# A change to a kernel

A Trainium2 kernel in raw Bass. Each change is traced through the code before it is run; then its result is given, and at the end why.

## The inputs

From the reference program:

~~~python
D_MODEL = 1024
BATCH = 1
SEQ = 256
DEPTH = 2
CTX_LEN = 256
GRID_W = 64
N_MOD = 9
D_FF = 2816
NORM_EPS = 1e-6
RWKV_HEAD = 64
D_RWKV = 3 * D_MODEL // 4
RWKV_HEADS = D_RWKV // RWKV_HEAD
DECAY_RANK = 64
ICLR_RANK = 64
GATE_RANK = 128
DECAY_SCALE = 0.606531
GN_EPS = 64e-5
D_FOURIER = D_MODEL // 4
FOURIER_GROUPS = 4
FOURIER_GROUP = D_FOURIER // FOURIER_GROUPS
D_A_IN = 3 * D_RWKV + DECAY_RANK + ICLR_RANK + GATE_RANK
D_EVEN_IN = D_A_IN + D_FOURIER
D_MIX_EVEN = D_RWKV + D_FOURIER
D_CONV = 3 * D_MODEL // 4
CONV_WIDTH = 31
POOL_WIDTHS = (2, 4, 8, 16)
D_POOL = D_MODEL // 4
POOL_GROUP = D_POOL // len(POOL_WIDTHS)
D_ODD_IN = 2 * D_CONV + D_POOL
D_MIX_ODD = D_CONV + D_POOL
DN_ALPHA = (2.0 * DEPTH) ** 0.25
DN_BETA = (8.0 * DEPTH) ** -0.25
LN_EPS = 1e-5
RG_WIDTH = D_MODEL
RG_BLOCKS = 16
RG_BLOCK = RG_WIDTH // RG_BLOCKS
CONV_W = 4
RG_C = 8.0
GLA_HEADS = 4
GLA_DK = (D_MODEL // 2) // GLA_HEADS
GLA_DV = D_MODEL // GLA_HEADS
GLA_RANK = 16
MLA_V = 128
def setup_inputs(seed=0):
    out = dict(first_inputs(seed))
    for name, value in second_inputs(seed + 1).items():
        if name != "x":
            out[name + "_2"] = value
    return out
def setup_inputs(seed=0):
    import zlib
    import numpy as np
    out = dict(_drawn_inputs(seed))
    spreads = {}
    factors = {'ctx': 3.627,
     'c_ctx': 5.616,
     'e_k_k': 6.907,
     'e_gn_w': 6.038,
     'e_gn_b': 8.0,
     'o_conv_b': 8.0,
     'o_cnorm_g': 4.989,
     'o_pool_scale': 3.985,
     'mod_b_2': 4.684,
     'conv_b_2': 8.0,
     'rg_ba_2': 31.733,
     'rg_bx_2': 8.0,
     'gla_wa2_2': 3.402,
     'gla_ba_2': 8.0,
     'gla_norm_g_2': 8.0,
     'q_norm_g_2': 8.0,
     'kv_norm_g_2': 8.0}
    for name, (base, spread) in spreads.items():
        noise = np.random.default_rng([zlib.crc32(name.encode()), seed]).standard_normal(out[name].shape)
        drawn = base * np.exp(spread * noise) if base else spread * noise
        out[name] = __import__('jax').numpy.asarray(drawn.astype(out[name].dtype))
    for name, factor in factors.items():
        out[name] = (out[name] * factor).astype(out[name].dtype)
    return out
~~~

## The kernel

This version passes the check below. Parts that the changes do not touch are left out, as marked.

~~~python
from contextlib import ExitStack
import numpy as np
import concourse.bass as bass
from concourse import mybir
ALU = mybir.AluOpType
ACT = mybir.ActivationFunctionType
AX = mybir.AxisListType
F32 = mybir.dt.float32
I32 = mybir.dt.int32
P = 128
D = 1024
DT = D // P
S = 256
FF = 2816
# ... lines 15 to 22 stand in the diff
ALPHA = 4.0 ** 0.25
TWO_PI = 2.0 * np.pi
VEC_LIST = [("c", 8), ("c_ctx", 8), ("c_2", 8), ("norm_g", 48), ("final_g", 8), ("ada_b", 144), ("mod_b_2", 144),
# ... lines 26 to 30 left out
VEC_AT = {}
_n = 0
for _name, _rows in VEC_LIST:
    VEC_AT[_name] = _n
# ... lines 35 to 42 stand in the diff
        nonlocal n
        full = np.zeros((P, a.shape[1]), np.float32)
        full[:a.shape[0]] = a
        parts.append(full)
        at[name] = (n, a.shape[1])
        n += a.shape[1]
# ... lines 49 to 65 left out
    up = [i[:, None] < i[None, :], i[:, None] > i[None, :]]
# ... lines 67 to 71 left out
        both = np.concatenate([pick(u) for u in up], 1)
# ... lines 73 to 93 left out
class Events:
    def __init__(self, names):
        self.names = names
        self.first = [0]
        for of in names:
            self.first.append(self.first[-1] + len(of))
    def after(self, chunk, name):
# ... lines 101 to 117 stand in the diff
def build(nc, t, out, table_at, stop=None):
    stop = STOP if stop is None else stop
    with ExitStack() as ctx:
        def sb(name, shape, dt=F32):
            return ctx.enter_context(nc.sbuf_tensor(name, shape, dt))
        def sem(name):
# ... lines 124 to 145 stand in the diff
            a = ARENA[:, first:first + n]
            names = "abcd"[:len(shape)]
            return a if len(shape) == 1 else a.rearrange(
                f"p ({' '.join(names)}) -> p {' '.join(names)}", **dict(zip(names, shape)))
        H = region(0, [FT, 2 * S])
        SQ = Y
        PIECES = 4
# ... lines 153 to 155 left out
        def vec(name, i, n=1):
            a = VEC_AT[name] + i
# ... lines 158 to 173 stand in the diff
        s_silu = sem("silu_ready")
        s_sq = sem("squares_ready")
        s_ns = sem("norm_sum_done")
# ... lines 177 to 193 stand in the diff
            sec["t1"] = sec["ends"][-1]
            count["w"] += PAIRS + 4
            count["t"] = sec["t1"]
            count["silu"] += FT
            plan.append(sec)
            return sec
# ... lines 200 to 209 left out
            return sec
# ... lines 211 to 220 stand in the diff
            a = wslot(c)[:, 0:2 * DT * 2 * P]
            return a.rearrange("p (g k n) -> p g k n", g=2, k=DT)
        def wide(c, kt, cols=2 * P):
# ... lines 224 to 247 left out
        YO = X[:, 1, 0:RT]
        MU = sb("MU", [P, 2, 20])
        OKA = sb("OKA", [P, RT])
        WC = sb("WC", [P, 2, RT, 2])
# ... lines 252 to 260 stand in the diff
        MD, ND, NO, IMD, M4I, N2I, ET2I = [unit(7 + i) for i in range(7)]
# ... lines 262 to 1117 left out
        def gla_plan():
# ... lines 1119 to 1131 left out
            count["t"] = m["sq"] + 2
            wo = t["even_w_out_2"][0].rearrange("(k p) n -> p k n", p=P)
# ... lines 1134 to 1140 stand in the diff
                        sp.dma_start(RGW[b * HD:(b + 1) * HD, g], src[b]).then_inc(s_gw, 16)
                sp.dma_start(WA2[0:16], t["gla_wa2_2"][0]).then_inc(s_gw, 16)
# ... lines 1143 to 1145 left out
        def gla_phases(layer):
# ... lines 1147 to 1151 left out
            def pe(pe, mm):
                pe.wait_ge(s_y, n_y)
# ... lines 1154 to 1420 left out
        MXS = sb("MXS", [P, 2, 6])
# ... lines 1422 to 1446 left out
        def mla_phases(layer):
# ... lines 1448 to 1574 left out
            def dve(dve, V, link):
# ... lines 1576 to 1640 left out
                    out_(h)
# ... lines 1642 to 1662 stand in the diff
            n[name] += PIECES if name == "y" else 1
            return n[name]
        def sum_squares(T, scale, e, centred=False):
            seqs = T // S
            for i in range(PIECES):
                ks = slice(DT // PIECES * i, DT // PIECES * (i + 1))
                add("squares", [X[:, s, ks] for s in range(seqs)], [SQ[:, ks, s * S:(s + 1) * S] for s in range(seqs)],
                    x_waits(ks.stop, n["x"] - PIECES + 1 + i if centred else None))
            add("sum", T, SQ, DT, [bump("sq") for i in range(PIECES)], n["rs"])
# ... lines 1672 to 1681 stand in the diff
        def feed(i, layer, k, w):
# ... lines 1683 to 1686 left out
        def deepnorm(at, then):
            add("xsum", [x_waits(k + 1) for k in range(DT)], n["rs"], bump("ns"))
# ... lines 1689 to 1694 stand in the diff
                add("gates", layer, 5, 1.0, False)
# ... lines 1696 to 1699 left out
                done_t[0] = mixers[name]["t1"]
# ... lines 1701 to 1722 stand in the diff
                return
            for layer in (2, 3):
                at = 24 * (layer - 2)
# ... lines 1726 to 1735 left out
        n_final = n["x"]
# ... lines 1737 to 1747 stand in the diff
            def load_gu(sec, j, u):
# ... lines 1749 to 1758 left out
            for sec in plan:
                if sec["w0"] > last_chunk:
                    continue
                if sec["kind"] == "ffn":
# ... lines 1763 to 1766 left out
                    with steps(sp, 2, PAIRS - 1, 2) as j:
                        for u in range(2):
                            sp.wait_ge(s_mm, j * per + (base + per * (u - 1)))
# ... lines 1770 to 1775 left out
                else:
                    if "first" in sec:
                        sec["first"](sp)
                    for j, (src, tiles) in enumerate(sec["chunks"]):
                        c = sec["w0"] + j
                        free(c)
                        kt, n = src.shape[1], src.shape[2]
                        ns = slice(0, n)
                        halves = [(slice(0, kt // 2), ns), (slice(kt // 2, kt), ns)] if kt > 1 else \
                            [(slice(0, 1), slice(0, n // 2)), (slice(0, 1), slice(n // 2, n))]
                        for ks, cs in halves:
# ... lines 1787 to 1826 stand in the diff
            def wait_bank(idx, dyn=None):
                if dyn is not None:
# ... lines 1829 to 1847 stand in the diff
                    for q in range(2):
                        for g in range(2):
                            idx = t0 + per * u + (2 * q + g if per == 4 else q)
                            bank = PS[idx % 4]
                            if per == 4 or g == 0:
                                wait_bank(idx, None if dyn is None else dyn * per)
                            o = bank[:, :] if per == 4 else bank[:, g * S:(g + 1) * S]
                            for k in range(DT):
                                if u == 0 and q == 0 and g == 0 and k % (DT // PIECES) == 0:
                                    pe.wait_ge(s_y, n_y - PIECES + 1 + k // (DT // PIECES))
                                last = mm(o, gate_up(c)[:, g, k, q * P:(q + 1) * P], Y[:, k, 0:T],
# ... lines 1859 to 1888 stand in the diff
                    for u in range(2):
# ... lines 1890 to 1898 left out
            def total(T, src, kt, n_sq, n_rs):
                if n_rs:
                    pe.wait_ge(s_rs, n_rs)
                for k in range(kt):
                    if k % (kt // len(n_sq)) == 0:
                        pe.wait_ge(s_sq, n_sq[k // (kt // len(n_sq))])
# ... lines 1905 to 1933 stand in the diff
                        for q, v in ph[1][k]:
# ... lines 1935 to 1937 left out
                elif ph[0] == "do":
                    if ph[1]:
# ... lines 1940 to 1956 stand in the diff
            link = Chain(act, s_act)
            def ffn(sec):
                T, t0, per, k0 = sec["T"], sec["t0"], sec["per"], sec["silu0"]
                def gate(f, u, dyn):
                    idx = t0 + (2 * u if per == 4 else u)
                    act.wait_ge(s_mm, idx + 1 if dyn is None else dyn * (per // 2) + (idx + 1))
                    back = t0 + (per // 2) * (u - 1)
                    if dyn is not None:
                        act.wait_ge(s_ev, dyn * (per // 2) + back)
                    elif back > 0:
                        act.wait_ge(s_ev, back)
                    bank = idx if dyn is None else idx + per
                    A(SIL[:, u % 2, 0:T], PS[bank % 4][:, 0:T], ACT.Silu).then_inc(s_silu, 1)
                gate(0, 0, None)
                gate(1, 1, None)
                with steps(act, 2, FT, 4) as f:
                    for u in range(4):
                        gate(f, u, f)
            def squares(src, dst, n_wait, kt=DT):
# ... lines 1976 to 1980 left out
            def root(T, scale, e, n, n_y, n_x):
                act.wait_ge(s_ns, n)
                if n_y:
                    act.wait_ge(s_y, n_y)
# ... lines 1985 to 2001 stand in the diff
                elif ph[0] == "mix":
                    mixers[ph[1]]["act"](act, A, link, ph)
        @block.vector
# ... lines 2005 to 2038 stand in the diff
                    if layer < 2:
                        link(V.tensor_scalar(HG[:, s, :], g, w, None, ALU.mult))
                    else:
# ... lines 2042 to 2125 stand in the diff
                link(V.reciprocal(RS[:, 0:S], RS[:, 0:S]))
                link(V.tensor_tensor(X[:, 0], X[:, 0], RS[:, 0:S].unsqueeze(1).to_broadcast([P, DT, S]), ALU.mult))
                for i in range(DT):
                    ins = V.tensor_scalar(X[:, 0, i], X[:, 0, i], g[:, i:i + 1], None, ALU.mult)
                ins.then_inc(s_xr, 1)
                dve.wait_ge(s_xr, n_x)
# ... lines 2132 to 2143 left out
            def center(n_ns, n_x):
# ... lines 2145 to 2147 left out
                for i in range(PIECES):
                    x = X[:, 0, kt * i:kt * (i + 1)]
                    V.tensor_tensor(x, x, RS[:, 0:S].unsqueeze(1).to_broadcast([P, kt, S]),
                                    ALU.subtract).then_inc(s_xr, 1)
                dve.wait_ge(s_xr, n_x)
            def layer_norm(n_rs, at, n_x, then, n_y):
                if then:
                    scale_of(*then)
                dve.wait_ge(s_rs, n_rs)
                link(V.reciprocal(RS[:, 0:S], RS[:, 0:S]))
                kt = DT // PIECES
                for i in range(0, DT, kt):
                    x = X[:, 0, i:i + kt]
                    link(V.tensor_tensor(x, x, RS[:, 0:S].unsqueeze(1).to_broadcast([P, kt, S]), ALU.mult))
# ... lines 2162 to 2168 stand in the diff
                        dve.wait_ge(s_xr, n_x)
                    if then:
# ... lines 2171 to 2191 stand in the diff
                    ffn(F[args[0]])
                elif kind == "do":
                    if ph[3]:
# ... lines 2195 to 2208 stand in the diff
def kernel(**inputs):
    import concourse.bacc as bacc
    from concourse.bass_utils import run_bass_kernel_spmd
# ... lines 2212 to 2224 stand in the diff
~~~

## The check

Each version is built for the chip and then run in the instruction-level simulator with its race detector on. The run must end, and the outputs must be finite and agree with the reference within bounds. A version can fail by a data race, a semaphore race, a deadlock, NaN or inf, wrong values, a read of memory that it has not written, or a refusal by the build. The simulator fills memory that was never written with NaN and refuses most reads of bytes that still belong to an earlier tile.

## Change 1, to the kernel above

~~~diff
--- before.py
+++ after.py
@@ -15,8 +15,11 @@
 FT = FF // P
 PAIRS = FT // 2
 NMOD = 9
-ADA_COLS = 512
-ADA_CHUNKS = NMOD * D // ADA_COLS
+MT = NMOD * D // P
+PRE = 4
+PRE_COLS = 512
+PRE_TILES = PRE * PRE_COLS // P
+GROUP = 4
 SLOT = FT * 2 * P
 HD = 64
 RT = 6
@@ -35,8 +38,9 @@
     _n += _rows
 VEC_ROWS = _n
 AR = 16384
-VEC_TILES = -(-VEC_ROWS // P)
-VEC_LOADS = sum((VEC_AT[_name] + _rows - 1) // P - VEC_AT[_name] // P + 1 for _name, _rows in VEC_LIST)
+ADA_GROUPS = [(0, tile) for tile in range(PRE_TILES, MT, GROUP)]
+ADA_GROUPS += [(layer, tile) for layer in range(1, 4) for tile in range(0, MT, GROUP)]
+LAYER_GROUPS = [sum(of <= layer for of, _ in ADA_GROUPS) for layer in range(4)]
 def constant_table():
     parts, at, n = [], {}, 0
     def add(name, a):
@@ -101,17 +105,11 @@
         return self.first[chunk] + self.names[chunk].index(name) + 1
 class Chain:
     def __init__(self, eng, sem):
-        self.eng, self.sem, self.n, self.extra = eng, sem, 0, None
+        self.eng, self.sem, self.n = eng, sem, 0
     def __call__(self, ins):
         self.n += 1
         ins.then_inc(self.sem, 1)
-        self.eng.wait_ge(self.sem, self.n if self.extra is None else self.extra + self.n)
-    def loop(self, i, per_step, steps, trips):
-        self.extra, self.start, self.body, self.trips = i * per_step, self.n, per_step * steps, trips
-    def end(self):
-        assert self.n - self.start == self.body, (self.n - self.start, self.body)
-        self.n = self.start + self.body * self.trips
-        self.extra = None
+        self.eng.wait_ge(self.sem, self.n)
 def steps(eng, first, end, step):
     return eng.Fori(first, end - step + 1, step)
 STOP = 99
@@ -124,22 +122,23 @@
             return ctx.enter_context(nc.semaphore(name))
         ncols = table_at["resident"][1]
         CT = sb("CT", [P, ncols])
-        VEC = sb("VEC", [P, VEC_TILES * P])
+        VEC = sb("VEC", [P, VEC_ROWS])
         X = sb("X", [P, 2, DT, S])
         Y = sb("Y", [P, DT, 2 * S])
         ARENA = sb("ARENA", [P, AR])
         W = [sb(f"W{i}", [P, SLOT]) for i in range(2)]
-        ADAW = sb("ADAW", [P, 2, DT, ADA_COLS])
-        ACC = sb("ACC", [P, 2, 2, ADA_COLS])
+        ADAW = sb("ADAW", [P, 2, GROUP, D])
+        CB = sb("CB", [P, 2, D])
+        JUNK = sb("JUNK", [P, D])
         SIL = sb("SIL", [P, 2, 2 * S])
         RS = sb("RS", [P, 2 * S])
         MOD = sb("MOD", [P, 5, NMOD * DT])
         GS = sb("GS", [P, 2, DT])
         HG = sb("HG", [P, 2, DT])
-        SC = sb("SC", [P, 3, DT])
+        SC = sb("SC", [P, 2, DT])
         PSF = ctx.enter_context(nc.psum_tensor("PS", [P, 8 * 512], F32))
         PS = [PSF[:, 512 * i:512 * (i + 1)] for i in range(8)]
-        ADA_PS, NORM_PS, MISC_PS = PS[4], PS[5], PS[6]
+        NORM_PS = PS[5]
         def region(first, shape):
             n = int(np.prod(shape))
             assert first + n <= AR, (first, shape)
@@ -158,16 +157,16 @@
             return VEC[:, a:a + n]
         ident, ones = tab("ident"), tab("ones")
         eps = {e: tab("eps")[:, k:k + 1] for k, e in enumerate(("rms", "gn", "ln", "rms2", "one", "zero", "halfpi"))}
-        s_vec = sem("vec_rows_loaded")
+        s_vec = sem("vectors_loaded")
         s_tab = sem("table_loaded")
-        s_x = sem("x_rows_loaded")
-        s_xT = sem("x_transposed")
-        s_xc = sem("x_copied")
+        s_x = sem("x_loaded")
+        s_cb = sem("c_rows_loaded")
+        s_c2 = sem("second_c_rows_loaded")
         s_sc = sem("silu_c_ready")
-        s_adaw = [sem(f"ada_weights_loaded{i}") for i in range(2)]
-        s_acc = sem("ada_acc_ready")
-        s_col = sem("ada_columns_summed")
-        s_mod = sem("mods_copied")
+        s_pre = [sem(f"first_modulation_weights_loaded{i}") for i in range(PRE)]
+        s_adaw = [sem(f"modulation_rows_loaded{i}") for i in range(2)]
+        s_acc = sem("modulation_group_done")
+        s_junk = sem("products_thrown_away")
         s_w = [sem(f"weights_loaded{i}") for i in range(2)]
         s_mm = sem("dense_tile_done")
         s_ev = sem("dense_tile_read")
@@ -177,17 +176,15 @@
         s_rs = sem("root_ready")
         s_xr = sem("x_ready")
         s_y = sem("y_ready")
-        s_o = sem("out_transposed")
-        s_oc = sem("out_copied")
         s_out = sem("out_written")
         s_dve = sem("vector_chain")
         s_act = sem("scalar_chain")
         plan = []
-        count = {"w": 0, "t": VEC_TILES, "silu": 0}
-        def ffn(gu, down, T, ada, mod, k, scale):
+        count = {"w": 0, "t": PRE, "silu": 0}
+        def ffn(gu, down, T, groups, mod, k, scale):
             tiles = 2 if T == S else 4
             sec = dict(kind="ffn", gu=gu.rearrange("(k p) n -> p k n", p=P), down=down.rearrange("(k p) n -> p k n", p=P),
-                       T=T, ada=ada, w0=count["w"], t0=count["t"], silu0=count["silu"], per=tiles, mod=mod, k=k,
+                       T=T, groups=groups, w0=count["w"], t0=count["t"], silu0=count["silu"], per=tiles, mod=mod, k=k,
                        scale=scale)
             sec["ends"] = [sec["t0"] + tiles * (j + 1) for j in range(PAIRS)]
             sec["ends"] += [sec["ends"][-1] + 2 * (j + 1) for j in range(4)]
@@ -211,10 +208,7 @@
         f1, f2 = t["ffn1_w_gu"], t["ffn2_w_gu"]
         d1, d2 = t["ffn1_w_down"], t["ffn2_w_down"]
         fi, fo = t["ffn_in_2"], t["ffn_out_2"]
-        VROWS = region(11264, [VEC_TILES, P])
-        OUT = region(0, [2, D])
-        ada_src = [t["ada_w"][0], t["ada_w"][1], t["mod_w_2"][0], t["mod_w_2"][1]]
-        ada_src = [a.rearrange("(k p) n -> p k n", p=P) for a in ada_src]
+        PREW = region(0, [PRE, DT, PRE_COLS])
         def wslot(c):
             return W[c % 2]
         def gate_up(c):
@@ -252,9 +246,9 @@
         NT, TQ, CH = 2, RT // 2, 4
         UNIT = RT * 2 * HD
         AWF = ADAW[:, :, :, :].rearrange("p a b c -> p (a b c)")
-        ACF = ACC[:, :, :, :].rearrange("p a b c -> p (a b c)")
+        CBF = CB[:, :, :].rearrange("p a b -> p (a b)")
         def unit(i, n=1):
-            t_, k = (W[0], i) if i < 7 else (W[1], i - 7) if i < 14 else (AWF, i - 14) if i < 24 else (ACF, i - 24)
+            t_, k = (W[0], i) if i < 7 else (W[1], i - 7) if i < 14 else (AWF, i - 14) if i < 24 else (CBF, i - 24)
             return t_[:, UNIT * k:UNIT * (k + n)]
         KR = [unit(0, 2), unit(2, 2)]
         KH, BH, VC = unit(4), unit(5), unit(6)
@@ -1134,7 +1128,7 @@
             m["pout"] = proj([(wo[:, :, 256 * j:256 * (j + 1)], pair) for j in range(4)])
             m["t1"] = count["t"]
             def first(sp):
-                sp.wait_ge(s_acc, 4 * ADA_CHUNKS)
+                sp.wait_ge(s_acc, len(ADA_GROUPS))
                 for g, name in enumerate(("rg_wa_2", "rg_wx_2")):
                     src = t[name][0].rearrange("(f b) i j -> b i f j", b=2)
                     for b in range(2):
@@ -1642,21 +1636,27 @@
                 proj_add(dve, V, m["pout"])
             add("do", pe, act, dve)
         mixers = {}
-        F = [ffn(f1[0], d1[0], 2 * S, (0, 4, 14), 0, 2, 0.5)]
+        few = [1, 0] * 5 + [1] + [1, 1, 1, 0]
+        F = [ffn(f1[0], d1[0], 2 * S, [2] * 11 + [3, 3, 2, 2], 0, 2, 0.5)]
         mixers["rwkv"] = rwkv_plan()
-        F += [ffn(f2[0], d2[0], S, (1, 0, 18), 0, 8, 0.5),
-              ffn(f1[1], d1[1], S, (2, 0, 18), 1, 2, 0.5)]
+        F += [ffn(f2[0], d2[0], S, few, 0, 8, 0.5),
+              ffn(f1[1], d1[1], S, few, 1, 2, 0.5)]
         mixers["conv"] = conv_plan()
-        F += [ffn(f2[1], d2[1], S, (3, 0, 18), 1, 8, 0.5),
-              ffn(fi[0, 0], fo[0, 0], S, None, 2, 2, 0.5)]
+        F += [ffn(f2[1], d2[1], S, few, 1, 8, 0.5),
+              ffn(fi[0, 0], fo[0, 0], S, few, 2, 2, 0.5)]
         mixers["gla"] = gla_plan()
-        F += [ffn(fi[0, 1], fo[0, 1], S, None, 2, 8, 0.5),
-              ffn(fi[1, 0], fo[1, 0], S, None, 3, 2, 0.5)]
+        F += [ffn(fi[0, 1], fo[0, 1], S, [0] * 15, 2, 8, 0.5),
+              ffn(fi[1, 0], fo[1, 0], S, [0] * 15, 3, 2, 0.5)]
         mixers["mla"] = mla_plan()
-        F += [ffn(fi[1, 1], fo[1, 1], S, None, 3, 8, 0.5)]
+        F += [ffn(fi[1, 1], fo[1, 1], S, [0] * 15, 3, 8, 0.5)]
         ends = [e for sec in plan for e in sec["ends"]]
+        group0 = 0
+        for sec in F:
+            sec["group0"] = group0
+            group0 += sum(sec["groups"])
+        assert group0 == len(ADA_GROUPS)
         phases = []
-        n = dict(sq=0, ns=0, rs=0, y=0, x=0, mod=1)
+        n = dict(sq=0, ns=0, rs=0, y=0, x=0)
         def add(kind, *args):
             phases.append((kind, *args))
         def bump(name):
@@ -1672,10 +1672,9 @@
             add("root", T, scale, e, bump("ns"), n["y"], n["x"])
             return bump("rs")
         def x_waits(k=DT, n_x=None):
-            done = done_t[0] - (DT - k) if done_t[0] > VEC_TILES else VEC_TILES
             n_x = n["x"] if n_x is None else n_x
-            return [(s_xc, 2 * DT), (s_ev, done)] + ([(s_xr, n_x)] if n_x else [])
-        done_t = [VEC_TILES]
+            return ([(s_ev, done_t[0] - (DT - k))] if done_t[0] > PRE else [(s_x, 16)]) + ([(s_xr, n_x)] if n_x else [])
+        done_t = [PRE]
         def norm(layer, k, T):
             n_rs = sum_squares(T, 1.0 / D, "rms")
             add("rms", layer, 3 * k, T, n_rs, vec("norm_g", 24 * layer + 8 * k, 8), bump("y"))
@@ -1689,6 +1688,8 @@
             n["x"] += PIECES
             add("center", n["ns"], n["x"])
             n_rs = sum_squares(S, 1.0 / D, "ln", centred=True)
+            if not then:
+                n["x"] += PIECES - 1
             add("layer_norm", n_rs, at, bump("x"), then, bump("y") if then else None)
         def mixer(name, layer):
             if name in mixers:
@@ -1701,22 +1702,18 @@
         def program():
             norm(0, 0, 2 * S)
             feed(0, 0, 0, 0.5)
-            bump("mod")
             norm(0, 1, 2 * S)
             mixer("rwkv", 0)
             if stop == 1:
                 return
             norm(0, 2, S)
             feed(1, 0, 2, 0.5)
-            add("mods", 1, 0, 18, bump("mod"))
             norm(1, 0, S)
             feed(2, 1, 0, 0.5)
-            add("mods", 2, 0, 18, bump("mod"))
             norm(1, 1, S)
             mixer("conv", 1)
             norm(1, 2, S)
             feed(3, 1, 2, 0.5)
-            add("mods", 3, 0, 18, bump("mod"))
             n_rs = sum_squares(S, 1.0 / D, "rms")
             add("scaled", n_rs, vec("final_g", 0, 8), bump("x"))
             if stop == 2:
@@ -1737,11 +1734,10 @@
         block = ctx.enter_context(nc.Block())
         @block.sync
         def _(sp):
-            sp.dma_start(CT[:], t["table"][:, 0:ncols]).then_inc(s_tab, 16)
-            for s, name in ((0, "x"), (1, "ctx")):
-                for h in range(2):
-                    sp.dma_start(Y[:, :, :].rearrange("p a b -> p (a b)")[:, (2 * s + h) * D:(2 * s + h + 1) * D],
-                                 t[name][0, h * P:(h + 1) * P, :]).then_inc(s_x, 16)
+            sp.dma_start(X[:, :, :, :].rearrange("p s k n -> p (s k n)"), t["xT"]).then_inc(s_x, 16)
+            for c in range(PRE):
+                sp.dma_start(PREW[:, c].rearrange("p k n -> p (k n)"), t["ada_columns"][c * P:(c + 1) * P, :])\
+                    .then_inc(s_pre[c], 16)
             def free(c):
                 if c >= 2:
                     sp.wait_ge(s_mm, ends[c - 2])
@@ -1787,40 +1783,28 @@
                             sp.dma_start(wide(c, kt, n)[:, ks, cs], src[:, ks, cs]).then_inc(s_w[c % 2], 16)
                     if "then" in sec:
                         sec["then"](sp)
-            for h in range(2):
-                sp.wait_ge(s_oc, 2 * (h + 1))
-                sp.dma_start(out[h * P:(h + 1) * P, :], OUT[:, h]).then_inc(s_out, 16)
-            sp.wait_ge(s_out, 32)
+            for i in range(PIECES):
+                ks = slice(DT // PIECES * i, DT // PIECES * (i + 1))
+                sp.wait_ge(s_xr, n_final - PIECES + 1 + i)
+                sp.dma_start(out[:, ks.start * S:ks.stop * S], X[:, 0, ks].rearrange("p k n -> p (k n)")).then_inc(s_out, 16)
+            sp.wait_ge(s_out, 16 * PIECES)
         @block.gpsimd
         def _(pool):
-            for name, rows in VEC_LIST:
-                src = t[name]
-                r = src.rearrange(f"{' '.join('abcd'[:len(src.shape)])} -> ({' '.join('abcd'[:len(src.shape)])})")
-                r = r.rearrange("(r c) -> r c", c=P)
-                at, done = VEC_AT[name], 0
-                while done < rows:
-                    n = min(rows - done, P - (at + done) % P)
-                    q = at + done
-                    pool.dma_start(VROWS[q % P:q % P + n, q // P, :], r[done:done + n, :]).then_inc(s_vec, 16)
-                    done += n
-            for layer in range(1 if stop == 1 else 4):
-                if layer == 1 and "rwkv" in mixers:
+            for g, (layer, tile) in enumerate(ADA_GROUPS):
+                if g == 0:
+                    pool.wait_ge(s_mm, PRE)
+                if g == LAYER_GROUPS[1]:
                     pool.wait_ge(s_feat, 1)
                     rwkv_scan_pool(pool, 0)
                     scan_over(pool, 0)
                     pool.wait_ge(s_feat, 2)
                     rwkv_scan_pool(pool, 1)
                     scan_over(pool, 1)
-                for u in range(2):
-                    if 18 * layer + u >= 2:
-                        pool.wait_ge(s_acc, 18 * layer + u - 1)
-                    pool.dma_start(ADAW[:, u], ada_src[layer][:, :, u * ADA_COLS:(u + 1) * ADA_COLS])\
-                        .then_inc(s_adaw[u], 16)
-                with steps(pool, 2, ADA_CHUNKS, 2) as c:
-                    for u in range(2):
-                        pool.wait_ge(s_acc, c + (18 * layer + u - 1))
-                        pool.dma_start(ADAW[:, u], ada_src[layer][:, :, bass.ds((c + u) * ADA_COLS, ADA_COLS)])\
-                            .then_inc(s_adaw[u], 16)
+                    pool.dma_start(CB[:, 0], t["c_2"].to_broadcast([P, D])).then_inc(s_c2, 16)
+                if g >= 2:
+                    pool.wait_ge(s_acc, g - 1)
+                pool.dma_start(ADAW[:, g % 2].rearrange("p a b -> p (a b)"), t["ada_rows"][g * P:(g + 1) * P, :])\
+                    .then_inc(s_adaw[g % 2], 16)
         @block.tensor
         def _(pe):
             mm = nc.tensor.matmul
@@ -1829,19 +1813,16 @@
                     pe.wait_ge(s_ev, dyn + (idx - 3))
                 elif idx >= 4:
                     pe.wait_ge(s_ev, idx - 3)
-            def columns(layer, c, dyn=None):
-                a = 18 * layer + c
-                pe.wait_ge(s_acc, a + 1 if dyn is None else dyn + (a + 1))
-                seqs = 2 if layer == 0 else 1
-                for s in range(seqs):
-                    for q in range(4):
-                        col = s * 128 + 4 * c + q if dyn is None else bass.ds(dyn * 4 + (s * 128 + 4 * c + q), 1)
-                        o = ADA_PS[:, col:col + 1] if dyn is None else ADA_PS[:, col]
-                        last = mm(o, ACC[:, a % 2, s, q * P:(q + 1) * P], ones[:, 0:1], start=True, stop=True)
-                last.then_inc(s_col, 1)
+            def columns(c):
+                pe.wait_ge(s_pre[c], 16)
+                for q in range(PRE_COLS // P):
+                    for k in range(DT):
+                        last = mm(PS[c][:, 2 * q:2 * q + 2], PREW[:, c, k, q * P:(q + 1) * P], SC[:, :, k],
+                                  start=(k == 0), stop=(k == DT - 1))
+                last.then_inc(s_mm, 1)
             def ffn(sec, n_y):
                 T, w0, t0, per = sec["T"], sec["w0"], sec["t0"], sec["per"]
-                def unit(j, u, dyn, ada):
+                def unit(u, dyn):
                     c = w0 + u
                     n_w = 32 * (c // 2 + 1)
                     pe.wait_ge(s_w[c % 2], n_w if dyn is None else dyn * 16 + n_w)
@@ -1859,30 +1840,10 @@
                                           start=(k == 0), stop=(k == DT - 1))
                             if per == 4 or g == 1:
                                 last.then_inc(s_mm, 1)
-                    if ada:
-                        layer, first, _ = sec["ada"]
-                        for v in range(2):
-                            columns(layer, first + 2 * u + v, None if dyn is None else dyn * 2)
-                if sec["ada"] and sec["ada"][1] == 0:
-                    pe.wait_ge(s_mod, sec["ada"][0] + 1)
-                units_ada = sec["ada"][2] // 2 if sec["ada"] else 0
-                pairs = units_ada // 2
-                if pairs:
-                    with steps(pe, 0, 2 * pairs, 2) as j:
-                        for u in range(2):
-                            unit(j, u, j, True)
-                rest = 2 * pairs
-                if units_ada % 2:
-                    unit(rest, rest, None, True)
-                    rest += 1
-                more = (PAIRS - rest) // 2
-                if more:
-                    with steps(pe, 0, 2 * more, 2) as j:
-                        for u in range(2):
-                            unit(j, rest + u, j, False)
-                    rest += 2 * more
-                if rest < PAIRS:
-                    unit(rest, rest, None, False)
+                with steps(pe, 0, PAIRS - 1, 2) as j:
+                    for u in range(2):
+                        unit(u, j)
+                unit(PAIRS - 1, None)
                 pe.wait_ge(s_ev, t0 + per * PAIRS)
                 td = t0 + per * PAIRS
                 with steps(pe, 0, 4, 2) as j:
@@ -1905,29 +1866,19 @@
                     last = mm(NORM_PS[:, 0:T], ones, src[:, k, 0:T], start=(k == 0), stop=(k == kt - 1))
                 last.then_inc(s_ns, 1)
             pe.wait_ge(s_tab, 16)
-            pe.wait_ge(s_vec, 16 * VEC_LOADS)
-            for v in range(VEC_TILES):
-                rows = min(P, VEC_ROWS - v * P)
-                nc.tensor.transpose(PS[v // 4][:, (v % 4) * P:(v % 4) * P + rows], VROWS[0:rows, v, :],
-                                    ident[0:rows, 0:rows]).then_inc(s_mm, 1)
-            pe.wait_ge(s_ev, VEC_TILES)
-            for c in range(4):
-                columns(0, c)
-            pe.wait_ge(s_x, 64)
-            for s in range(2):
-                for k in range(DT):
-                    if 8 * s + k >= 2:
-                        pe.wait_ge(s_xc, 8 * s + k - 1)
-                    for h in range(2):
-                        src = Y[:, :, :].rearrange("p a b -> p (a b)")
-                        src = src[:, (2 * s + h) * D + k * P:(2 * s + h) * D + (k + 1) * P]
-                        last = nc.tensor.transpose(PS[6 + k % 2][:, h * P:(h + 1) * P], src, ident)
-                    last.then_inc(s_xT, 1)
+            pe.wait_ge(s_sc, 1)
+            columns(0)
+            columns(1)
+            first = True
             for ph in phases:
                 if ph[0] == "ffn":
                     ffn(F[ph[1]], ph[2])
                 elif ph[0] == "sum":
                     total(*ph[1:])
+                    if first:
+                        columns(2)
+                        columns(3)
+                        first = False
                 elif ph[0] == "xsum":
                     pe.wait_ge(s_rs, ph[2])
                     for k in range(DT):
@@ -1940,17 +1891,6 @@
                         ph[1](pe, mm)
                 elif ph[0] == "mix":
                     mixers[ph[1]]["pe"](pe, mm, ph)
-            if n_final:
-                pe.wait_ge(s_xr, n_final)
-            pe.wait_ge(s_ev, done_t[0])
-            for h in range(2):
-                for g in range(2):
-                    if 2 * h + g >= 2:
-                        pe.wait_ge(s_oc, 2 * h + g - 1)
-                    for k in range(4):
-                        last = nc.tensor.transpose(PS[g][:, k * P:(k + 1) * P], X[:, 0, 4 * g + k, h * P:(h + 1) * P],
-                                                   ident)
-                    last.then_inc(s_o, 1)
         @block.scalar
         def _(act):
             A = nc.scalar.activation
@@ -1985,17 +1925,29 @@
                 if n_x:
                     act.wait_ge(s_xr, n_x)
                 A(RS[:, 0:T], NORM_PS[:, 0:T], ACT.Sqrt, bias=eps[e], scale=scale).then_inc(s_rs, 1)
-            act.wait_ge(s_ev, VEC_TILES)
+            act.dma_start(VEC[:, :], t["vectors"]).then_inc(s_vec, 16)
+            act.dma_start(CT[:], t["table"][:, 0:ncols]).then_inc(s_tab, 16)
+            for i, name in enumerate(("c", "c_ctx")):
+                act.dma_start(CB[:, i], t[name].to_broadcast([P, D])).then_inc(s_cb, 16)
+            act.wait_ge(s_vec, 16)
             A(SC[:, 0, :], vec("c", 0, DT), ACT.Silu)
-            A(SC[:, 1, :], vec("c_ctx", 0, DT), ACT.Silu)
-            A(SC[:, 2, :], vec("c_2", 0, DT), ACT.Silu).then_inc(s_sc, 1)
+            A(SC[:, 1, :], vec("c_ctx", 0, DT), ACT.Silu).then_inc(s_sc, 1)
+            act.wait_ge(s_tab, 16)
+            first = True
             for ph in phases:
                 if ph[0] == "ffn":
+                    if ph[1] == 1:
+                        act.wait_ge(s_c2, 16)
+                        A(CB[:, 0], CB[:, 0], ACT.Silu).then_inc(s_sc, 1)
                     ffn(F[ph[1]])
                 elif ph[0] == "squares":
                     squares(*ph[1:])
                 elif ph[0] == "root":
                     root(*ph[1:])
+                    if first:
+                        act.wait_ge(s_cb, 32)
+                        A(CB[:, :], CB[:, :], ACT.Silu).then_inc(s_sc, 1)
+                        first = False
                 elif ph[0] == "do":
                     if ph[2]:
                         ph[2](act, A, link)
@@ -2005,34 +1957,36 @@
         def _(dve):
             V = nc.vector
             link = Chain(dve, s_dve)
-            def ada(layer, c, dyn=None):
-                a = 18 * layer + c
-                n_w = 16 * (a // 2 + 1)
-                dve.wait_ge(s_adaw[a % 2], n_w if dyn is None else dyn * 8 + n_w)
-                if dyn is not None:
-                    dve.wait_ge(s_col, dyn + (a - 1))
-                elif a >= 2:
-                    dve.wait_ge(s_col, a - 1)
-                for s in range(2 if layer == 0 else 1):
-                    which = s if layer < 2 else 2
-                    for k in range(DT):
-                        sc = SC[:, which, k:k + 1]
-                        if k == 0:
-                            link(V.tensor_scalar(ACC[:, a % 2, s, :], ADAW[:, a % 2, k, :], sc, None, ALU.mult))
-                        else:
-                            ins = V.scalar_tensor_tensor(ACC[:, a % 2, s, :], ADAW[:, a % 2, k, :], sc,
-                                                         ACC[:, a % 2, s, :], ALU.mult, ALU.add)
-                            if k < DT - 1 or (layer == 0 and s == 0):
-                                link(ins)
+            def ada(g):
+                layer, tile = ADA_GROUPS[g]
+                dve.wait_ge(s_adaw[g % 2], 16 * (g // 2 + 1))
+                for i in range(GROUP):
+                    w = ADAW[:, g % 2, i]
+                    if layer == 0:
+                        n_ = GROUP * g + i
+                        if n_:
+                            dve.wait_ge(s_junk, n_)
+                        V.scalar_tensor_tensor(JUNK[:, :], w, 1.0, CB[:, 1], ALU.mult, ALU.mult,
+                                               accum_out=MOD[:, 4, tile + i:tile + i + 1]).then_inc(s_junk, 1)
+                    ins = V.scalar_tensor_tensor(w, w, 1.0, CB[:, 0], ALU.mult, ALU.mult,
+                                                 accum_out=MOD[:, layer, tile + i:tile + i + 1])
                 ins.then_inc(s_acc, 1)
-            def mods(layer, c0, c1, n):
-                dve.wait_ge(s_col, 18 * layer + c1)
-                bias = vec("ada_b", 72 * layer, 72) if layer < 2 else vec("mod_b_2", 72 * (layer - 2), 72)
-                a, b = 4 * c0, 4 * c1
-                if layer == 0:
-                    link(V.tensor_tensor(MOD[:, 4, a:b], ADA_PS[:, 128 + a:128 + b], bias[:, a:b], ALU.add))
-                V.tensor_tensor(MOD[:, layer, a:b], ADA_PS[:, a:b], bias[:, a:b], ALU.add).then_inc(s_mod, 1)
-                dve.wait_ge(s_mod, n)
+                if g + 1 in LAYER_GROUPS:
+                    dve.wait_ge(s_acc, g + 1)
+                    a = PRE_TILES if layer == 0 else 0
+                    for m in (0, 4) if layer == 0 else (layer,):
+                        link(V.tensor_tensor(MOD[:, m, a:MT], MOD[:, m, a:MT], bias(layer)[:, a:MT], ALU.add))
+            def bias(layer):
+                return vec("ada_b", MT * layer, MT) if layer < 2 else vec("mod_b_2", MT * (layer - 2), MT)
+            def first_mods():
+                per = PRE_TILES // PRE
+                for c in range(PRE):
+                    dve.wait_ge(s_mm, c + 1)
+                    a = per * c
+                    pv = PS[c][:, 0:2 * per].rearrange("p (q s) -> p s q", s=2)
+                    V.tensor_tensor(MOD[:, 4, a:a + per], pv[:, 1], bias(0)[:, a:a + per], ALU.add)
+                    V.tensor_tensor(MOD[:, 0, a:a + per], pv[:, 0], bias(0)[:, a:a + per], ALU.add).then_inc(s_ev, 1)
+                dve.wait_ge(s_ev, PRE)
             def gates(layer, k, w, ctx_too):
                 for s, m in ((0, layer), (1, 4))[:2 if ctx_too else 1]:
                     g = MOD[:, m, 8 * k:8 * k + 8]
@@ -2042,84 +1996,73 @@
                         link(V.tensor_scalar(HG[:, s, :], g, 1.0, w / ALPHA, ALU.add, ALU.mult))
             def ffn(sec):
                 T, t0, per, k0 = sec["T"], sec["t0"], sec["per"], sec["silu0"]
-                def hidden(q, u, dyn):
-                    idx = t0 + per * u + (2 * q if per == 4 else q)
-                    f = 2 * u + q
-                    if dyn is None:
+                done = [sec["group0"]]
+                def rows(slot):
+                    for _ in range(slot):
+                        ada(done[0])
+                        done[0] += 1
+                if sec is F[0]:
+                    dve.wait_ge(s_sc, 2)
+                elif sec is F[1]:
+                    dve.wait_ge(s_sc, 3)
+                for u in range(PAIRS):
+                    n_ = sec["groups"][u]
+                    for q in range(2):
+                        rows(n_ // 2 if q else n_ - n_ // 2)
+                        idx = t0 + per * u + (2 * q if per == 4 else q)
+                        f = 2 * u + q
                         dve.wait_ge(s_silu, k0 + f + 1)
                         if per == 4:
                             dve.wait_ge(s_mm, idx + 2)
-                        o = H[:, f, 0:T]
-                    else:
-                        dve.wait_ge(s_silu, dyn * 2 + (k0 + f + 1))
-                        if per == 4:
-                            dve.wait_ge(s_mm, dyn * per + (idx + 2))
-                        o = region(0, [FT * 2 * S])[:, bass.ds(dyn * (4 * S) + f * 2 * S, T)]
-                    up = PS[(idx + 1) % 4][:, :] if per == 4 else PS[idx % 4][:, S:2 * S]
-                    V.tensor_tensor(o, SIL[:, q, 0:T], up, ALU.mult).then_inc(s_ev, per // 2)
-                def unit(u, dyn, with_ada):
-                    for q in range(2):
-                        if with_ada:
-                            layer, first, _ = sec["ada"]
-                            ada(layer, first + 2 * u + q, None if dyn is None else dyn * 2)
-                        hidden(q, u, dyn)
-                links = (16 - 1 if sec["ada"] and sec["ada"][0] == 0 else 7) * 2
-                units_ada = sec["ada"][2] // 2 if sec["ada"] else 0
-                pairs = units_ada // 2
-                if pairs:
-                    with steps(dve, 0, 2 * pairs, 2) as j:
-                        link.loop(j, links, 2, pairs)
-                        for u in range(2):
-                            unit(u, j, True)
-                        link.end()
-                rest = 2 * pairs
-                if units_ada % 2:
-                    unit(rest, None, True)
-                    rest += 1
-                more = (PAIRS - rest) // 2
-                if more:
-                    with steps(dve, 0, 2 * more, 2) as j:
-                        for u in range(2):
-                            unit(rest + u, j, False)
-                    rest += 2 * more
-                if rest < PAIRS:
-                    unit(rest, None, False)
+                        up = PS[(idx + 1) % 4][:, :] if per == 4 else PS[idx % 4][:, S:2 * S]
+                        V.tensor_tensor(H[:, f, 0:T], SIL[:, q, 0:T], up, ALU.mult).then_inc(s_ev, per // 2)
                 if sec is F[0]:
-                    mods(0, 4, ADA_CHUNKS, 2)
                     gates(0, 2, 0.5, True)
                 td = t0 + per * PAIRS
-                xf = X[:, :, :, :].rearrange("p s k n -> p s (k n)")
-                with steps(dve, 0, 4, 2) as j:
-                    for u in range(2):
-                        for q in range(2):
-                            idx = td + 2 * u + q
-                            n = 2 * u + q
-                            dve.wait_ge(s_mm, j * 2 + (idx + 1))
-                            for s in range(T // S):
-                                xs = xf[:, s, bass.ds(j * (2 * S) + n * S, S)]
-                                ins = V.scalar_tensor_tensor(xs, PS[idx % 4][:, s * S:(s + 1) * S],
-                                                             HG[:, s, bass.ds(j * 2 + n, 1)], xs, ALU.mult, ALU.add)
-                            ins.then_inc(s_ev, 1)
+                for u in range(4):
+                    rows(sec["groups"][PAIRS + u])
+                    for q in range(2):
+                        n = 2 * u + q
+                        idx = td + n
+                        dve.wait_ge(s_mm, idx + 1)
+                        for s in range(T // S):
+                            ins = V.scalar_tensor_tensor(X[:, s, n], PS[idx % 4][:, s * S:(s + 1) * S], HG[:, s, n:n + 1],
+                                                         X[:, s, n], ALU.mult, ALU.add)
+                        ins.then_inc(s_ev, 1)
                 dve.wait_ge(s_ev, sec["t1"])
             def rms(layer, k, T, n_rs, g, n_y):
                 seqs = T // S
-                for s, m in ((0, layer), (1, 4))[:seqs]:
-                    link(V.scalar_tensor_tensor(GS[:, s, :], MOD[:, m, 8 * (k + 1):8 * (k + 2)], 1.0, g, ALU.add,
-                                                ALU.mult))
-                dve.wait_ge(s_rs, n_rs)
-                link(V.reciprocal(RS[:, 0:T], RS[:, 0:T]))
+                first = n_y == PIECES
                 kt = DT // PIECES
-                for i in range(0, DT, kt):
+                def scales():
+                    for s, m in ((0, layer), (1, 4))[:seqs]:
+                        link(V.scalar_tensor_tensor(GS[:, s, :], MOD[:, m, 8 * (k + 1):8 * (k + 2)], 1.0, g, ALU.add,
+                                                    ALU.mult))
+                def normed(i):
                     for s in range(seqs):
                         link(V.tensor_tensor(Y[:, i:i + kt, s * S:(s + 1) * S], X[:, s, i:i + kt],
                                              RS[:, s * S:(s + 1) * S].unsqueeze(1).to_broadcast([P, kt, S]),
                                              ALU.mult))
+                def modulated(i):
                     for s, m in ((0, layer), (1, 4))[:seqs]:
                         for j in range(i, i + kt):
                             y = Y[:, j, s * S:(s + 1) * S]
                             ins = V.tensor_scalar(y, y, GS[:, s, j:j + 1], MOD[:, m, 8 * k + j:8 * k + j + 1],
                                                   ALU.mult, ALU.add)
                     ins.then_inc(s_y, 1)
+                if not first:
+                    scales()
+                dve.wait_ge(s_rs, n_rs)
+                link(V.reciprocal(RS[:, 0:T], RS[:, 0:T]))
+                if first:
+                    for i in range(0, DT, kt):
+                        normed(i)
+                    first_mods()
+                    scales()
+                for i in range(0, DT, kt):
+                    if not first:
+                        normed(i)
+                    modulated(i)
                 dve.wait_ge(s_y, n_y)
             def scaled(n_rs, g, n_x):
                 dve.wait_ge(s_rs, n_rs)
@@ -2162,7 +2105,9 @@
                     for j in range(i, i + kt):
                         ins = V.tensor_scalar(X[:, 0, j], X[:, 0, j], vec("ln_g_2", at + j), vec("ln_b_2", at + j),
                                               ALU.mult, ALU.add)
-                    if i + kt < DT:
+                    if not then:
+                        ins.then_inc(s_xr, 1)
+                    elif i + kt < DT:
                         link(ins)
                     else:
                         ins.then_inc(s_xr, 1)
@@ -2171,21 +2116,7 @@
                         modulate_piece(*then, i)
                 if then:
                     dve.wait_ge(s_y, n_y)
-            for v in range(0, VEC_TILES, 4):
-                m = min(4, VEC_TILES - v)
-                dve.wait_ge(s_mm, v + m)
-                V.tensor_copy(VEC[:, v * P:min((v + m) * P, VEC_ROWS)],
-                              PS[v // 4][:, 0:min(m * P, VEC_ROWS - v * P)]).then_inc(s_ev, m)
-            dve.wait_ge(s_ev, VEC_TILES)
-            dve.wait_ge(s_sc, 1)
-            for c in range(4):
-                ada(0, c)
-            mods(0, 0, 4, 1)
-            for s in range(2):
-                for k in range(DT):
-                    dve.wait_ge(s_xT, 8 * s + k + 1)
-                    V.tensor_copy(X[:, s, k, :], PS[6 + k % 2][:, 0:S]).then_inc(s_xc, 1)
-            dve.wait_ge(s_xc, 16)
+            dve.wait_ge(s_vec, 16)
             for ph in phases:
                 kind, args = ph[0], ph[1:]
                 if kind == "ffn":
@@ -2195,14 +2126,10 @@
                         ph[3](dve, V, link)
                 elif kind == "mix":
                     mixers[args[0]]["dve"](dve, V, link, ph)
-                elif kind in ("mods", "gates", "rms", "scaled", "modulate", "center", "layer_norm"):
-                    dict(mods=mods, gates=gates, rms=rms, scaled=scaled, modulate=modulate, center=center,
+                elif kind in ("gates", "rms", "scaled", "modulate", "center", "layer_norm"):
+                    dict(gates=gates, rms=rms, scaled=scaled, modulate=modulate, center=center,
                          layer_norm=layer_norm)[kind](*args)
-            for h in range(2):
-                for g in range(2):
-                    dve.wait_ge(s_o, 2 * h + g + 1)
-                    V.tensor_copy(OUT[:, h, g * 512:(g + 1) * 512], PS[g][:, :]).then_inc(s_oc, 1)
-INPUTS = ["x", "ctx", "ada_w", "ffn1_w_gu", "ffn1_w_down", "ffn2_w_gu", "ffn2_w_down", "mod_w_2", "ffn_in_2", "ffn_out_2",
+INPUTS = ["ffn1_w_gu", "ffn1_w_down", "ffn2_w_gu", "ffn2_w_down", "ffn_in_2", "ffn_out_2",
           "e_w_in", "e_w_up", "e_a_up", "e_g_up", "e_w_out", "o_w_in", "o_pool_w", "o_w_out", "positions_2",
           "even_w_in_2", "rg_wa_2", "rg_wx_2", "gla_wa2_2", "even_w_out_2", "odd_w_in_2", "w_q_up_2", "w_kv_up_2",
           "odd_w_out_2"]
@@ -2212,13 +2139,25 @@
     nc = bacc.Bacc("TRN2", target_bir_lowering=False, num_devices=1)
     table, table_at = constant_table()
     arrays, t = {}, {}
-    for name in INPUTS + [v for v, _ in VEC_LIST]:
-        a = np.ascontiguousarray(inputs[name])
+    laid = {name: inputs[name] for name in INPUTS}
+    for name in ("c", "c_ctx", "c_2"):
+        laid[name] = np.asarray(inputs[name]).reshape(1, D)
+    laid["table"] = table
+    rows = np.concatenate([np.asarray(inputs[name]).reshape(-1, P) for name, _ in VEC_LIST], 0)
+    laid["vectors"] = rows.T
+    both = np.stack([np.asarray(inputs[name]).reshape(S, DT, P) for name in ("x", "ctx")])
+    laid["xT"] = both.transpose(3, 0, 2, 1).reshape(P, 2 * DT * S)
+    w = [np.asarray(a) for a in (*inputs["ada_w"], *inputs["mod_w_2"])]
+    pre = w[0][:, :PRE * PRE_COLS].reshape(DT, P, PRE, PRE_COLS)
+    laid["ada_columns"] = pre.transpose(2, 1, 0, 3).reshape(PRE * P, DT * PRE_COLS)
+    by_rows = [a.T.reshape(MT, P, D) for a in w]
+    laid["ada_rows"] = np.concatenate([by_rows[layer][tile:tile + GROUP].transpose(1, 0, 2).reshape(P, GROUP * D)
+                                       for layer, tile in ADA_GROUPS], 0)
+    for name, a in laid.items():
+        a = np.ascontiguousarray(a)
         arrays[f"in_{name}"] = a
         t[name] = nc.dram_tensor(f"in_{name}", a.shape, mybir.dt.from_np(a.dtype), kind="ExternalInput").ap()
-    arrays["in_table"] = table
-    t["table"] = nc.dram_tensor("in_table", table.shape, F32, kind="ExternalInput").ap()
-    out = nc.dram_tensor("out_0", [S, D], F32, kind="ExternalOutput").ap()
+    out = nc.dram_tensor("out_0", [P, DT * S], F32, kind="ExternalOutput").ap()
     build(nc, t, out, table_at)
     r = run_bass_kernel_spmd(nc, [arrays], core_ids=[0])
-    return np.asarray(r.results[0]["out_0"]).reshape(1, S, D)
+    return np.asarray(r.results[0]["out_0"]).reshape(P, DT, S).transpose(2, 1, 0).reshape(1, S, D)
~~~

### Trace

1. Hunks in order.
 - Constants: `MT = 72`, `PRE = 4`, `PRE_TILES = 16`, `GROUP = 4`; `ADA_GROUPS`, `LAYER_GROUPS`.
 - `Chain` loses `loop`/`end`.
 - Buffers: `VEC` shrinks, `ADAW` is reshaped, `ACC` becomes `CB`, `JUNK` is added, `SC` shrinks, and `ADA_PS`/`MISC_PS` go.
 - Semaphores are replaced (`s_cb`, `s_c2`, `s_pre`, `s_junk`); `count["t"]` starts at 4; `PREW` takes the arena; units 24 and up move to `CB`.
 - The gla `first` wait, the `groups` lists, `x_waits`, and the last `layer_norm` count change.
 - SP: x and first columns loaded, output in four pieces. Pool: group DMAs and `c_2`. PE: `columns`, one ffn loop, transposes removed. ACT: three loads kinds and Silu. DVE: `ada`, `first_mods`, unrolled ffn, `rms`.
 - Host: new layouts.

2. Do the counts of groups agree? Layer 0 covers tiles 16 to 71: 14 groups. Layers 1 to 3 have 18 each, total 68; `LAYER_GROUPS = [14, 32, 50, 68]`. `F[0]` takes 22+3+3+2+2 = 32. `few` sums to 6+3 = 9, used four times: 36. 32+36 = 68, so `assert group0 == len(ADA_GROUPS)` holds. Layers 0 and 1 finish in `F[0]`, layer 2 in `F[1]` and `F[2]`, layer 3 in `F[3]` and `F[4]`; for layers 1 to 3 this precedes the layer's first `norm` or modulation.

3. Is any `MOD` column read early? The first `rms` reads tiles 0 to 15, all from `first_mods`. `gates(0, 2, ...)` reads tiles 16 to 23, after 22 groups of `F[0]`; group 13 has already added the bias for `(0, 4)` over 16 to 71. Closed.

4. Startup PE. `PREW` is 4·8·512 = 16384 elements, exactly `AR`. `columns(c)` waits `s_pre[c]`, and `s_sc` ≥ 1 covers both `SC` rows because the increment is on the second activation of a FIFO engine. Each q runs k = 0..7 complete before the next `start`, so the bank-wide clear of written-bits meets no open group; the Trainium skill's PSUM page says the clear leaves data alone. Output is `[P, 2]` at columns 2q, with `PREW` `[P,128]` and `SC[:, :, k]` `[P,2]`: legal. DVE views 8 columns as `p s q`, s = 0 for c, 1 for c_ctx, matching `SC`.
 H also occupies the arena. Could DVE write it while `PREW` is still read? `first_mods` waits `s_mm` 1..4 before the first ffn, so all four column jobs are finished.

5. Deadlock at the start? PE: columns 0, 1, then `total`, then columns 2, 3. ACT squares need only `s_x`. Root needs `s_ns`, issued before columns 2. DVE's `normed` needs `s_rs`, then waits `s_mm` 3, 4. No cycle. `normed` overwrites `SQ` (= `Y`) only after the root, hence after the sum's matmuls. The `s_ev` count becomes 4. PE tile idx 4 waits `s_ev ≥ 1`, idx 7 waits 4: each bank has been read.

6. PE ffn loop: `steps(pe, 0, 10, 2)` gives j = 0, 2, 4, 6, 8, ten units, then unit 10. At j = 4, u = 1 the weight wait is 64 + 32·(c//2+1): two earlier trips of 32 on that slot. Bank shift is j·per, a multiple of 4 for per 2 or 4. At the last unit idx = t0 + 10·per, consistent with `sec["ends"]`. DVE unrolled: f = 2u+q reaches 21, and waits k0+22 = the silu count.
 ACT: for `F[0]`, gate f = 2 waits `s_ev` 2·2 + 4 − 2 = 6, which is hidden 0 done after the 4 startup counts. Closed.

7. `ADAW` ring. Pool DMA g waits `s_acc ≥ g-1`, thus group g−2 is finished; DVE waits 16·(g//2+1). For g = 0, 2, 31: counts 16, 32, 256 on the proper slot. Only one load per slot is outstanding, so the full count cannot be met by another load.
 Within a group `JUNK` is guarded: instruction number 4g+i waits `s_junk ≥ 4g+i`. Its read of `w` precedes the in-place write of `w` by the next DVE instruction. Could that write overtake? The Trainium skill's VectorE page has the next op start only after the pipe empties; the stale hazard it warns of is read after write, and here it is write after read. The bias addition does read the accumulators, and `dve.wait_ge(s_acc, g + 1)` stands before it. For column 4 the last `JUNK` instruction precedes that one on the same FIFO. Closed.

8. Does `scalar_tensor_tensor` with `accum_out` sum over the row? The intended value is the dot product of a weight row with c. Operands are fp32 SBUF, same start partition, one `[P,1]` accumulator. The Trainium skill does not give this op's reduction; no printed line contradicts a sum, so the point stays as a residual risk.

9. `CB`. Initial loads wait 32 in ACT, then one Silu gives `s_sc` = 2, which DVE waits for in `F[0]`. ACT's Silu sits after the first root and needs only the loads. For c_2, the Pool DMA follows `s_feat` 1, the scan, `s_feat` 2, the second scan and `scan_over`. DVE reads of `CB` end with `F[0]`; the features come from the mixer behind it, so the ordering looks sound, although the increment of `s_feat` is left out.
 Suspicion: `CBF` carries units 24 and 25 (768 each, 1536 of 2048), and `CB[:, 0]` overlaps both. Formerly `ACC` was rewritten only by DVE in `F[1]`, whereas the DMA now lands directly after `scan_over(pool, 1)`. Does any engine still use those units? The users and `scan_over` are left out. The neighbouring units 14 to 23 in `ADAW` were already overwritten by Pool at that very point. This is plausible but not proven; it is the main open hazard.
 ACT waits `s_c2` 16 before the second Silu, and DVE waits `s_sc` 3: no early read.

10. X and output. `X` is loaded whole and `x_waits` gives `(s_x, 16)` while `done_t[0] == 4`, later `s_ev`. Final `layer_norm` increments `s_xr` four times; `n["x"]` grows by 3 plus `bump` 1, so SP's waits n_final−3..n_final match pieces of two tiles. All four stores total 64, as waited. DVE does no more work on X afterwards, provided the one call without `then` is the last; those lines are left out.
 Removing the closing transposes removes their `s_o`/`s_oc` waits on both sides.

11. Host layouts. `xT` is (p, sequence, k, token), as `X`. `vectors` is rows transposed, so `vec("c")[p, k]` = c[128k+p], agreeing with the k-split of `ada_columns`. `ada_rows` puts weight column 128·tile+p on partition p with D along the row, agreeing with the natural order in `CB`. The output reshape (P, DT, S) to (S, DT, P) is right.

12. Space: `VEC` shrinks by under 128 columns, `ADAW` and `CB` equal the former sizes, `JUNK` adds 4096 bytes per partition. Named buffers of any size sum to roughly 192 KB; the limit is about 208 KiB, leaving room for CT and VEC as far as the printed part shows. The full total cannot be formed.

13. Weighing: semaphore counts, banks, startup order and layouts all close. The riskiest new access is the DMA into `CB[:, 0]` over units 24 and 25; it is held by `scan_over(pool, 1)` ahead of it and `act.wait_ge(s_c2, 16)` behind it. The possible failure there is a data race, which the printed lines do not establish. The forecast is a pass.

Verdict before the run: it passes the check (chance of passing: 77 in 100).

### Result

The version passed the check.

## Why change 1 passed

A near version failed with a data race:

~~~text
RaceCondition: Single-core race (core 0)
WRITE(JUNK) without proper synchronization with prior op WRITE(JUNK) which is DVE instruction #36, but this WRITE is only synchronized with DVE instructions through #35.
Prior Instruction I-12480 : DVE TensorScalarPtr wait:S[modulation_rows_loaded0]>=16 out=[dt.float32@JUNK_set:[[1024, 128], [1, 1024]], dt.float32@MOD_set+16:[[360, 128], [1, 1]]] in=[dt.float32@ADAW_set:[[8192, 128], [1, 1024]], 1, dt.float32@CB_set:[[2048, 128], [1, 1024]]] op0=AluOpType.mult reverse0=False op1=AluOpType.mult reverse1=False apply_transpose=False is_tensor_scalar_addr=False is_scalar_tensor_tensor=True is_tensor_tensor_scan=False negate_second_output=False 
[cut]
~~~

From that version to this one (the hunks that bear on the fault; 2 others are left out):

~~~diff
--- before.py
+++ after.py
@@ -162,8 +162,10 @@
         s_x = sem("x_loaded")
         s_cb = sem("c_rows_loaded")
+        s_c2 = sem("second_c_rows_loaded")
         s_sc = sem("silu_c_ready")
         s_pre = [sem(f"first_modulation_weights_loaded{i}") for i in range(PRE)]
         s_adaw = [sem(f"modulation_rows_loaded{i}") for i in range(2)]
         s_acc = sem("modulation_group_done")
+        s_junk = sem("products_thrown_away")
         s_w = [sem(f"weights_loaded{i}") for i in range(2)]
         s_mm = sem("dense_tile_done")
@@ -1960,7 +1962,13 @@
                 dve.wait_ge(s_adaw[g % 2], 16 * (g // 2 + 1))
                 for i in range(GROUP):
-                    for which, m in ((0, layer), (1, 4))[:2 if layer == 0 else 1]:
-                        ins = V.scalar_tensor_tensor(JUNK[:, :], ADAW[:, g % 2, i], 1.0, CB[:, which], ALU.mult, ALU.mult,
-                                                     accum_out=MOD[:, m, tile + i:tile + i + 1])
+                    w = ADAW[:, g % 2, i]
+                    if layer == 0:
+                        n_ = GROUP * g + i
+                        if n_:
+                            dve.wait_ge(s_junk, n_)
+                        V.scalar_tensor_tensor(JUNK[:, :], w, 1.0, CB[:, 1], ALU.mult, ALU.mult,
+                                               accum_out=MOD[:, 4, tile + i:tile + i + 1]).then_inc(s_junk, 1)
+                    ins = V.scalar_tensor_tensor(w, w, 1.0, CB[:, 0], ALU.mult, ALU.mult,
+                                                 accum_out=MOD[:, layer, tile + i:tile + i + 1])
                 ins.then_inc(s_acc, 1)
                 if g + 1 in LAYER_GROUPS:
~~~

The likeliest break was the throwaway product. `JUNK` is one buffer, written in this version once per tile for layer 0 by vector instructions with no other link. In the near version both products of a layer 0 tile, and the one product of every other tile, went to `JUNK[:, :]` with no wait. Its message names the prior write, with outputs `JUNK_set` and `MOD_set+16` and input `CB_set` (the c product of tile 16), as DVE instruction #36; the later write was synchronized only through #35. The later instruction is cut, but the loop makes it likely the c_ctx product of the same tile.

Here only the c_ctx product writes `JUNK`, increments `s_junk`, and every such write after the first runs behind `dve.wait_ge(s_junk, n_)`: waits 1 to 55 for 56 writes. The c product goes into `w` in place, a different slice for each tile of a group, so layers 1 to 3 write no `JUNK`. Pool reloads a slot only after `pool.wait_ge(s_acc, g - 1)`.

The deciding rule comes from the message: program order on DVE alone does not order two writes of the same bytes; a semaphore wait does. The added semaphore `s_c2` is not tied to this message; its effect alone is not run.

On a chip. No chip run of this version is shown, and a pass in the simulator leaves that open.

The trace in hindsight. The forecast was right. Step 7 decided it, by the `s_junk` guard.

False there: "next op start only after the pipe empties". The VectorE page adds that an op that is not held starts earlier, so this reason does not close the in-place write; the pass shows only that the checker accepts it.

Step 5, "ACT squares need only `s_x`": ACT first passes `act.wait_ge(s_vec, 16)` and `act.wait_ge(s_tab, 16)`, both on loads it issued itself.

Step 9, "DVE reads of `CB` end with `F[0]`": layers 2 and 3 read `CB[:, 0]` in `F[1]` to `F[4]`; only reads of the first contents end there.

Steps 9, 10 and 12 rested on left-out lines. In the simulator, the pass settles the `accum_out` sum and the units 24 and 25 doubt.

To carry over. When a change adds a discarded output shared by consecutive vector instructions, check that each write to it comes behind a wait that covers the previous one or an explicit drain, or give the output its own bytes.
